# A change to a kernel

A Trainium2 kernel in Tile. Each change is traced through the code before it is run; then its result is given, and at the end why.

## The inputs

From the reference program:

~~~python
D_MODEL = 1024
BATCH = 1
SEQ = 1024
DEPTH = 2
A_HEADS = 4
A_QK_DIM = 64
A_V_DIM = 2 * A_QK_DIM
A_QK_COLS = A_HEADS * 2 * A_QK_DIM
A_WIDTH = A_HEADS * A_V_DIM
ROPE_THETA = 500000.0
ROPE_DIM = A_QK_DIM // 4
Q_BLOCK = 128
NEG_INF = -1e30
C_WIDTH = 512
CONV_WIDTH = 3
R_HEADS = 4
R_QK_DIM = 64
R_V_DIM = 2 * R_QK_DIM
R_QK_COLS = R_HEADS * R_QK_DIM
R_WIDTH = R_HEADS * R_V_DIM
R_CHUNK = 128
RET_THETA = 10000.0
N_BRANCH = 3
BRANCH_WIDTH = 512
EPS = 1e-6
SPLIT_SIZES = (A_QK_COLS, A_QK_COLS, A_WIDTH, A_WIDTH,
               C_WIDTH, C_WIDTH, C_WIDTH, C_WIDTH,
               R_QK_COLS, R_QK_COLS, R_WIDTH, R_WIDTH,
               N_BRANCH * D_MODEL)
IN_COLS = sum(SPLIT_SIZES)
D_MIX = D_MODEL
CONV_WIDTH_2 = D_MIX // 4
CONV_GROUPS = 4
CONV_K = 31
MLA_HEADS = 8
MLA_NOPE = 64
MLA_ROPE = 32
MLA_QK = MLA_NOPE + MLA_ROPE
MLA_V = 64
MLA_WIDTH = MLA_HEADS * MLA_V
Q_LORA = 768
KV_LORA = 256
ROPE_THETA_2 = 10000.0
SG_HEADS = 4
SG_CHUNK = 128
def setup_inputs(seed=0):
    out = dict(first_inputs(seed))
    for name, value in second_inputs(seed + 1).items():
        if name != "x":
            out[name + "_2"] = value
    return out
def setup_inputs(seed=0):
    import zlib
    import numpy as np
    out = dict(_drawn_inputs(seed))
    spreads = {}
    factors = {'attn_subln_g': 8.0,
     'final_norm_g': 3.452,
     'conv_b_2': 4.823,
     'conv_ln_g_2': 35.232,
     'conv_ln_b_2': 64.0,
     'conv_pw_b_2': 45.36,
     'q_norm_g_2': 4.593,
     'qk_q_g_2': 5.279,
     'qk_k_g_2': 4.459,
     'sg_ln_g_2': 64.0,
     'sg_ln_b_2': 200.0,
     'sg_b_2': 6.468,
     'branch_norm_g_2': 5.282}
    for name, (base, spread) in spreads.items():
        noise = np.random.default_rng([zlib.crc32(name.encode()), seed]).standard_normal(out[name].shape)
        drawn = base * np.exp(spread * noise) if base else spread * noise
        out[name] = __import__('jax').numpy.asarray(drawn.astype(out[name].dtype))
    for name, factor in factors.items():
        out[name] = (out[name] * factor).astype(out[name].dtype)
    return out
~~~

## The kernel

This version passes the check below. Parts that the changes do not touch are left out, as marked.

~~~python
import math
from contextlib import ExitStack
import numpy as np
import concourse.bass as bass
import concourse.tile as tile
from concourse import mybir
from concourse._compat import with_exitstack
F32 = mybir.dt.float32
F32R = mybir.dt.float32r
I32 = mybir.dt.int32
AF = mybir.ActivationFunctionType
ALU = mybir.AluOpType
# ... lines 13 to 15 left out
P = 128
T = 1024
HW = 512
KD = 8
# ... lines 20 to 29 left out
PLAN = {
# ... lines 31 to 41 left out
}
WA = [
    [2, 0.7, 0.5, 0.22, 1.25, 2.5, 4, 5, 0, 9.8, 1.4, 8.82, 1, 3.25, 2.75, 2.5, 4.9, 2.81, 6.3, 5.6, 1, 2.5, 0.5, 0.5],
    [1, 0.69, 0.35, 0, 2, 3, 2.5, 2.25, 0, 2.7, 0, 4.15, 0, 1.5, 5.4, 2.5, 2.95, 4, 9, 1.38, 2, 0, 5.88, 0],
    [2, 0.98, 1, 0.17, 2, 7, 2, 5, 0, 0, 0, 6.3, 2.05, 2, 2.5, 2.95, 3.5, 2.4, 4.15, 4, 0, 1.7, 1, 6.97],
    [2, 1.4, 3, 0, 1.4, 2.8, 4, 2.8, 0, 10.5, 1, 4.91, 1.05, 2, 1.75, 2.5, 3.5, 4, 3.15, 4, 1.7, 1, 1.2, 4.42],
]
WR = [
    [1, 1.35, 1, 2, 1, 1, 0.95, 1, 2],
    [1.2, 1, 0.5, 2.8, 1.7, 0.7, 1, 1, 1],
# ... lines 52 to 60 stand in the diff
    def __init__(self, ctx, tc):
        self.ctx, self.tc, self.nc = ctx, tc, tc.nc
        self.n = self.j = 0
        self.hp = ctx.enter_context(tc.tile_pool(name="hp", bufs=1))
        self.wp = ctx.enter_context(tc.tile_pool(name="wp", bufs=3))
        self.rp = ctx.enter_context(tc.tile_pool(name="rp", bufs=2))
        self.dp = ctx.enter_context(tc.tile_pool(name="dp", bufs=1, space=DRAM))
        self.pj = ctx.enter_context(tc.tile_pool(name="pj", bufs=1, space=PSUM))
        self.pb = ctx.enter_context(tc.tile_pool(name="pb", bufs=4, space=PSUM))
        self.pm = ctx.enter_context(tc.tile_pool(name="pm", bufs=2, space=PSUM))
# ... lines 71 to 75 left out
    def t(self, pool, tag, shape, dt=F32, bufs=None):
        kw = {} if bufs is None else {"bufs": bufs}
        return pool.tile(shape, dt, tag=tag, name=self.uid(tag), **kw)
    def reserve(self, pool, tags):
        for tag, shape, dt, bufs in tags:
# ... lines 81 to 94 left out
    def dram(self, shape, s="d"):
        u = self.uid(s)
        return self.dp.tile(shape, F32, tag=u, name=u)
    def psj(self, i=None):
        self.j = 1 - self.j if i is None else i
# ... lines 100 to 104 left out
    def scores(self, nk, p, mask, m, products):
        for i, n0 in enumerate(range(0, nk, HW)):
# ... lines 107 to 109 left out
            self.nc.vector.tensor_tensor_reduce(
                out=p[:, n0:n1], in0=ps, in1=mask[:, HW + P + n0 - n1:] if n1 == nk else mask[:, 0:HW], scale=1.0,
                scalar=m[:, i - 1:i] if i else 3.0e38, op0=ALU.add, op1=ALU.min, accum_out=m[:, i:i + 1])
        return m[:, i:i + 1]
    def hi(self, out, x, scale=1.0):
        if isinstance(scale, float) and scale == 1.0:
            self.nc.scalar.activation(out, x, AF.Copy)
        else:
            self.nc.scalar.activation(out, x, AF.Copy, scale=scale)
    def lo(self, out, x, hi, scale=None, eng=None):
        eng = eng or self.nc.vector
        if scale is None:
            eng.tensor_tensor(out=out, in0=x, in1=hi.bitcast(F32), op=ALU.subtract)
        else:
            eng.scalar_tensor_tensor(out=out, in0=x, scalar=scale, in1=hi.bitcast(F32),
                                     op0=ALU.mult, op1=ALU.subtract)
    def split(self, pool, src, shape, tags, bufs=None, eng=None):
        raw = self.t(pool, tags[2], shape, F32, 2)
        self.nc.sync.dma_start(out=raw, in_=src)
# ... lines 129 to 133 left out
    def weights(self, src, cols, eng=None):
        raw = self.t(self.wp, "wr", [P, 1024], F32, WB[0])[:, :cols]
        self.nc.sync.dma_start(out=raw, in_=src)
        h = self.t(self.wp, "wh", [P, 1024], F32R, WB[1])[:, :cols]
        l = self.t(self.wp, "wl", [P, 1024], F32R, WB[2])[:, :cols]
        self.hi(h, raw)
        self.lo(l, raw, h, eng=eng or self.nc.gpsimd)
        return h, l
# ... lines 142 to 146 left out
    def unit(self, w, H, half, nk=KD, out=None):
        wh, wl = w
        ps = self.psj() if out is None else out
        for k in range(nk):
            s = slice(k * P, (k + 1) * P)
            hh, hl = H[half][k]
            self.mm3(ps, wh[:, s], wl[:, s], hh, hl, k == 0, k == nk - 1)
        return ps
    def units(self, ws, H, half):
        pss = [self.psj() if i < 2 and half == 0 else self.psb() for i in range(len(ws))]
        for k, i in [(k, i) for k in range(KD) for i in range(len(ws))]:
            s = slice(k * P, (k + 1) * P)
            self.mm3(pss[i], ws[i][0][:, s], ws[i][1][:, s], *H[half][k], k == 0, k == KD - 1)
        return pss
    def pair_weights(self, src0, src1, cols, pool):
        v, n = self.nc.vector, cols // 2
        raws = [self.t(self.wp, "wr", [P, 1024], F32, WB[0])[:, :cols], self.t(pool, "wr1", [P, 1024], F32, 2)[:, :cols]]
        for raw, src in zip(raws, (src0, src1)):
            self.nc.sync.dma_start(out=raw, in_=src)
        a11, a12, a21, a22 = (raw[:, i * n:(i + 1) * n] for raw in raws for i in range(2))
        ss = self.t(pool, "ss", [P, 1024], F32, 2)[:, :cols]
        s4 = self.t(pool, "s4", [P, HW], F32, 2)[:, :n]
        s2, s3 = ss[:, :n], ss[:, n:]
        v.tensor_tensor(out=s3, in0=a11, in1=a21, op=ALU.subtract)
        v.tensor_tensor(out=a21, in0=a21, in1=a22, op=ALU.add)
        v.tensor_tensor(out=s2, in0=a21, in1=a11, op=ALU.subtract)
        v.tensor_tensor(out=s4, in0=a12, in1=s2, op=ALU.subtract)
        out = []
        for x in (raws[0], ss, raws[1], s4):
            if x is s4:
                h, l = (self.t(pool, y, [P, HW], F32R, 2)[:, :n] for y in ("w4h", "w4l"))
            else:
                h = self.t(self.wp, "wh", [P, 1024], F32R, WB[1])[:, :cols]
                l = self.t(self.wp, "wl", [P, 1024], F32R, WB[2])[:, :cols]
            self.hi(h, x)
            self.lo(l, x, h, eng=self.nc.gpsimd)
            out.append((h, l))
        return out
    def product(self, ps, w, off, B, onto=False):
        for k, (bh, bl) in enumerate(B):
            s = slice(off + k * P, off + (k + 1) * P)
            self.mm3(ps, w[0][:, s], w[1][:, s], bh, bl, not onto and k == 0, k == len(B) - 1, skip_group_check=onto)
    def seven(self, ws, B, pool, use):
        w0, w23, w1, w4 = ws
        v, n = self.nc.vector, len(B["11"]) * P
        def add(out, ps, x):
            v.tensor_tensor(out=out, in0=ps, in1=x, op=ALU.add)
        X, Y = self.psb(), self.psj()
        m, u, c21 = (self.t(pool, x, [P, HW], F32, 2) for x in ("m", "u3", "c21"))
        self.product(X, w0, 0, B["11"])
        self.nc.scalar.activation(m, X, AF.Copy)
        self.product(Y, w23, 0, B["t2"])
        add(m, Y, m)
        self.product(X, w0, n, B["21"], True)
        use(0, 0, X)
        Z = self.psb()
        self.product(Z, w23, n, B["t3"])
        add(u, Z, m)
        V = self.psb()
        self.product(V, w1, 0, B["t1"])
        add(u, V, u)
        use(1, 1, u)
        self.product(Z, w1, n, B["t4"], True)
        add(c21, Z, m)
        use(1, 0, c21)
        self.product(V, w4, 0, B["22"], True)
        add(m, V, m)
        use(0, 1, m)
# ... lines 215 to 217 left out
    def rsqrt(self, m, shape, pool=None, key=""):
# ... lines 219 to 221 left out
        y = self.t(pool, "rsy" + key, sh)
        t = self.t(pool, "rst" + key, sh, bufs=1)
        q = self.t(pool, "rsq" + key, sh, bufs=1)
# ... lines 225 to 237 left out
    def square_add(self, acc, x, pool, tag="sqa", scale=1.0, bufs=1):
        sq = self.t(pool, tag if acc is None else "sq", [P, HW], bufs=1 if acc is None else bufs)
        self.nc.scalar.activation(sq, x, AF.Square, scale=scale)
        if acc is None:
# ... lines 242 to 244 left out
    def token_means(self, accs, n):
        ps = self.psm((P, 4 * len(accs)))
        for i, acc in enumerate(accs):
# ... lines 248 to 253 left out
    def spread(self, r):
        pr = self.psm((P, 4, P))
        for j in range(4):
            self.nc.tensor.transpose(pr[:, j, :], r[:, j:j + 1].to_broadcast([P, P]), self.ident)
        return pr.rearrange("p a b -> p (a b)")
# ... lines 259 to 262 left out
    def norm_to_h(self, xs, half, gain, pool, r, H):
        for k in range(KD):
            hh, hl = self.htile(half, k)
            h = self.t(pool, "hf", [P, HW], bufs=2)
            self.nc.vector.scalar_tensor_tensor(out=h, in0=xs[k], scalar=gain[:, k:k + 1], in1=r,
# ... lines 268 to 280 left out
    def stack(self, pool, x, tags, scale=None):
# ... lines 282 to 284 left out
        self.hi(a[u], x[u], scale or 1.0)
        self.hi(b[d], x[d], scale or 1.0)
        self.lo(a[d], x[u], a[u], scale)
        self.lo(b[u], x[d], b[d], scale)
# ... lines 289 to 305 left out
class Background:
    def __init__(self, c, load, H):
        self.c, self.load, self.H = c, load, H
        self.jobs, self.cur, self.w, self.left = [], None, None, 0
    def add(self, u, use):
        self.jobs.append((u, use))
        self.left += 8
    def one(self, u, use):
        w = self.w or self.load(u)
        self.w = self.load(self.jobs[0][0]) if self.jobs else None
        for f in range(2):
            ps = self.c.psj()
            for k in range(KD):
                ks = slice(k * P, (k + 1) * P)
                self.c.mm3(ps, w[0][:, ks], w[1][:, ks], *self.H[f][k], k == 0, k == KD - 1)
                if k == KD - 1:
                    use(f, ps)
                if k % 2:
                    yield
    def step(self, n):
        for _ in range(min(n, self.left)):
            if self.cur is None or next(self.cur, self) is self:
                self.cur = self.one(*self.jobs.pop(0))
                next(self.cur)
            self.left -= 1
    def between(self, stages, keep=0):
        total, weight, n, done = self.left - keep, sum(w for _, w in stages), 0, 0
        for what, w in stages:
            what()
# ... lines 335 to 338 left out
def block1_layer(c, a, l, H, rest, last):
    nc = c.nc
    v, g, s = nc.vector, nc.gpsimd, nc.scalar
    lam_init = 0.8 - 0.6 * math.exp(-0.3 * l)
    vec = c.vec1[l]
    spill = {}
    UP, DN = slice(0, 64), slice(64, 128)
    def load_unit(u):
        return c.weights(a["w1"][l, u], 1024)
    def manual():
# ... lines 349 to 364 stand in the diff
            ps = c.psm((P, 4, P))
            for j in range(m):
                nc.tensor.transpose(ps[:, j, :], src[:, (j0 + j) * P:(j0 + j + 1) * P], c.ident)
            c.hi(dst_hi[:, j0:j0 + m], ps[:, :m])
            c.lo(dst_lo[:, j0:j0 + m], ps[:, :m], dst_hi[:, j0:j0 + m])
    def store(o, key):
        spill[key] = []
        for f in range(2):
            d = c.dram([P, HW], "sp")
            nc.sync.dma_start(out=d, in_=o[:, fsl(f)])
            spill[key].append(d)
    def conv(pc, i):
        u0 = 16 + 4 * i
        ts = {}
        def values(f, ps):
            if f == 0:
                ts["u"] = c.t(pc, "u", [P, T + 2])
                g.memset(ts["u"][:, 0:2], 0.0)
            c.hi(ts["u"][:, 2 + f * HW:2 + (f + 1) * HW], ps)
        def gate_c(f, ps):
# ... lines 385 to 387 left out
            if f:
                y = ts["y"] = c.t(pc, "y", [P, T])
# ... lines 390 to 394 left out
        def gate_b(f, ps):
            y = ts["y"]
            v.tensor_tensor(out=y[:, fsl(f)], in0=ps, in1=y[:, fsl(f)], op=ALU.mult)
        def gate_z(f, ps):
            y = ts["y"]
            th = c.t(pc, "cth", [P, HW])
            s.activation(th, ps, AF.Tanh, scale=0.5)
            v.scalar_tensor_tensor(out=th, in0=th, scalar=1.0, in1=ps, op0=ALU.add, op1=ALU.mult)
            v.scalar_tensor_tensor(out=y[:, fsl(f)], in0=y[:, fsl(f)], scalar=0.5, in1=th, op0=ALU.mult, op1=ALU.mult)
            if f:
                store(y, (1, i))
        for j, use in enumerate((values, gate_c, gate_b, gate_z)):
            convs.append((u0 + j, use))
    convs = []
# ... lines 409 to 415 stand in the diff
            for f in range(2):
                s.activation(sq[f], o[:, fsl(f)], AF.Square)
            m = c.token_means(sq, 128)
            v.tensor_scalar(out=m, in0=m, scalar1=EPS, scalar2=None, op0=ALU.add)
            r.append(c.rsqrt(m, (P, 8)))
        def norm(f):
# ... lines 422 to 428 stand in the diff
    bg = Background(c, load_unit, H)
    with c.scope("C") as pc:
        with c.scope("A") as pa:
            CA = c.t(pa, "CA", [P, T]); nc.sync.dma_start(out=CA, in_=a["ropeA"][0])
            SA = c.t(pa, "SA", [P, T]); nc.sync.dma_start(out=SA, in_=a["ropeA"][1])
            mk = c.t(pa, "mk", [P, HW + P]); nc.sync.dma_start(out=mk, in_=a["mask"])
            lp = c.t(pc, "cth", [P, HW])[:, 0:256]
            nc.sync.dma_start(out=lp, in_=a["lam"][l:l + 1, :].to_broadcast([P, 256]))
            lj = c.t(pa, "lj", [P, 64])
            le = c.t(pa, "le", [P, 2])
            for i in range(2):
                v.tensor_tensor_reduce(out=lj, in0=lp[:, i * 128:i * 128 + 64], in1=lp[:, i * 128 + 64:i * 128 + 128],
                                       scale=1.0, scalar=0.0, op0=ALU.mult, op1=ALU.add, accum_out=le[:, i:i + 1])
# ... lines 442 to 445 left out
            gs = c.t(pa, "gs", [P, 1])
            v.tensor_scalar(out=gs, in0=vec[:, 8:9], scalar1=1.0 - lam_init, scalar2=0.5, op0=ALU.mult, op1=ALU.mult)
            maskA = [i + 8 if i < 8 else (i - 8 if i < 16 else i) for i in range(32)]
            raw = {}
            def proj(h, between=None):
                raw[h] = [None] * 3
                def use(i):
                    def evac(f, ps):
                        if f == 0:
                            raw[h][i] = c.t(pa, ("qr", "kr", "vr")[i], [P, T])
                        c.hi(raw[h][i][:, fsl(f)], ps)
                        if i < 2:
                            c.shuffle_add(pa, raw[h][i], CA, SA, f, maskA)
                    return evac
                if between is None:
                    for i in range(3):
                        bg.add(4 * h + i, use(i))
                    return
                with c.tc.high_priority(offset=FIRST_W * (l == 0)):
                    ws = [load_unit(4 * h + i) for i in range(3)]
                for f in range(2):
                    for i, ps in enumerate(c.units(ws, H, f)):
                        use(i)(f, ps)
                    if f == 0:
                        between()
            def prepare(pz, h):
                q, k, _ = raw[h]
                return c.stack(pz, q, ("q0", "q1"), -0.125), c.dup(pz, k, ("k0", "k1"), lows)
            def attend(pz, h, qs, ks, fin, nxt):
                vh = c.t(pz, "vh", [P, 8, P], F32R)
                vl = c.t(pz, "vl", [P, 8, P], F32R)
                pt, ws, o = {}, {}, []
                def scores(b):
                    nk = (b + 1) * P
                    sm = c.t(pz, "sm", [P, 6], bufs=4)
                    bq = slice(b * P, (b + 1) * P)
                    ps_ = []
                    for cc in range(2):
# ... lines 484 to 486 left out
                        p = c.t(pz, "pq"[cc], [P, T], bufs=2 - cc)
                        low = c.scores(nk, p, mk, sm[:, 2 + 2 * cc:4 + 2 * cc], products)
                        s.activation(p[:, :nk], p[:, :nk], AF.Exp, bias=low, scale=-1.0, accum_out=sm[:, cc:cc + 1])
                        ps_.append(p)
                    rs = c.t(pz, "rs", [P, 3], bufs=4)
# ... lines 492 to 497 left out
                def turned(b):
                    if b % 2 == 0:
                        ws[b // 2] = [c.t(pz, x, [P, 8, 256], F32R) for x in ("wth", "wtl")]
                    wh, wl = ws[b // 2]
                    off = (b % 2) * P
                    transposes(pt.pop(b), b + 1, wh[:, :, off:off + P], wl[:, :, off:off + P])
                def values(j):
                    if j == 0:
                        o.append(c.t(pz, "o", [P, T]))
                    wh, wl = ws.pop(j)
                    po = c.psm((P, 256))
                    nb = 2 * j + 2
                    for kb in range(nb):
                        cs = slice(0, 256) if kb < nb - 1 else slice(P, 256)
                        c.mm3(po[:, cs], vh[:, kb, :], vl[:, kb, :], wh[:, kb, cs], wl[:, kb, cs], kb == 0, kb == nb - 1)
                    s.activation(o[0][:, j * 256:(j + 1) * 256], po, AF.Copy)
                fin = list(fin)
                stages = [(lambda: transposes(raw.pop(h)[2], 8, vh, vl), WA[h][0])]
                if fin:
                    stages.append((fin.pop(0), WA[h][1]))
                for b in range(8):
                    stages.append((lambda b=b: scores(b), WA[h][4 + b]))
                    if b == 7:
                        stages.append((nxt, 0))
# ... lines 522 to 525 left out
                    if fin and b:
                        stages.append((fin.pop(0), WA[h][1 + b]))
                stages += [(lambda: turned(7), WA[h][19]), (lambda: values(3), WA[h][23])]
                return stages, o
            for i in range(4):
                conv(pc, i)
            with manual():
                proj(0, rest)
            with c.scope("AZ") as pz, manual():
                lows = c.padded(pz, ("kl0", "kl1"))
                qk, fin = [prepare(pz, 0)], ()
                for h in range(4):
                    if h in (0, 3):
                        more(CONVS[h])
                    if h == 0:
# ... lines 541 to 554 stand in the diff
        with c.scope("R") as pr, manual():
            CR = c.t(pr, "CR", [P, T]); nc.sync.dma_start(out=CR, in_=a["ropeR"][0])
            SR = c.t(pr, "SR", [P, T]); nc.sync.dma_start(out=SR, in_=a["ropeR"][1])
            m01 = c.t(pr, "m01", [P, P]); nc.sync.dma_start(out=m01, in_=a["m01"])
            xi = c.t(pr, "xi", [P, 4, P]); nc.sync.dma_start(out=xi, in_=a["xi"])
            vsc = c.t(pr, "vsc", [P, 4]); nc.sync.dma_start(out=vsc, in_=a["vsc"])
            maskR = [(i + 16) % 32 for i in range(32)]
            lows = c.padded(pr, ("ql0", "ql1"))
            base = 32
            raw = {}
            def pack(pair):
                def use(x, tag, scale):
                    def evac(f, ps):
                        if f == 0:
                            raw[x] = c.t(pr, tag, [P, T])
                        c.hi(raw[x][:, fsl(f)], ps, scale)
                        c.shuffle_add(pr, raw[x], CR, SR, f, maskR)
                    return evac
                bg.add(base + 6 * pair, use("q", "qr", 1.0))
                bg.add(base + 6 * pair + 1, use("k", "kr", 0.125))
            def values(h):
                def use(f, ps):
                    if f == 0:
                        raw["v"] = c.t(pr, "vr", [P, T])
                    c.hi(raw["v"][:, fsl(f)], ps)
                bg.add(base + 6 * (h // 2) + 2 + 2 * (h % 2), use)
            def prepare():
                return c.dup(pr, raw["q"], ("q0", "q1"), lows), c.stack(pr, raw["k"], ("k0", "k1"))
            def keys():
                kt = [c.t(pr, x, [P, 8, P], F32R) for x in ("kth", "ktl")]
                transposes(raw["k"], 8, *kt)
                return kt
            def retain(h, qk, kt, fin):
# ... lines 588 to 591 left out
                vh = c.t(pr, "vh", [P, 8, P], F32R)
                vl = c.t(pr, "vl", [P, 8, P], F32R)
                st = c.t(pr, "st", [P, 7, P], F32R)
                sps, o = {}, c.t(pr, "o", [P, T], bufs=2)
                def turned(j0):
# ... lines 597 to 599 left out
                    s.activation(vh[:, j0:j0 + 4], ps, AF.Copy, scale=vsc[:, h:h + 1])
                    v.scalar_tensor_tensor(out=vl[:, j0:j0 + 4], in0=ps, scalar=vsc[:, h:h + 1],
                                           in1=vh[:, j0:j0 + 4].bitcast(F32), op0=ALU.mult, op1=ALU.subtract)
                def scores(f):
# ... lines 604 to 608 left out
                    sf = c.t(pr, "sqf", [P, HW], bufs=2).rearrange("p (a b) -> p a b", a=4)
                    v.tensor_tensor(out=sf, in0=ps, in1=m01[:, None, :].to_broadcast([P, 4, P]), op=ALU.mult)
                    sh_ = c.t(pr, "shi", [P, 4, P], F32R, bufs=2)
                    sl_ = c.t(pr, "slo", [P, 4, P], F32R, bufs=2)
# ... lines 613 to 615 left out
                def states():
# ... lines 617 to 620 left out
                    acc = c.t(pr, "acc", [64, 7, P])
# ... lines 622 to 627 left out
                def result(f):
# ... lines 629 to 637 left out
                    v.tensor_tensor(out=o[:, fsl(f)].rearrange("p (j q) -> p j q", j=4), in0=po,
                                    in1=xi[:, h:h + 1, :].to_broadcast([P, 4, P]), op=ALU.mult)
                fin = list(fin) or [lambda: None] * 3
                def values_turned():
                    turned(0)
                    turned(4)
                order = [values_turned, fin[0], fin[1], states, lambda: scores(0), lambda: scores(1),
                         fin[2], lambda: result(0), lambda: result(1)]
                return list(zip(order, WR[h])), o
            pack(0)
            values(0)
            bg.step(bg.left - 8)
            qk, fin = prepare(), ()
            bg.step(6)
# ... lines 652 to 666 stand in the diff
                    kt = keys()
                    bg.step(2)
            bg.between([(st, 1) for st in fin], KEEP[5])
        with manual():
            bg.step(KEEP[5])
    gsp = {}
    M = [[None] * KD for _ in range(2)]
    with c.scope("G") as pg:
        def slot(nm, k):
            return tuple(c.t(pg, f"{nm}{x}_{k}", [P, HW], F32R) for x in "hl")
        c.reserve(pg, [("gs", [P, HW], F32, 2), ("br", [P, HW], F32, 2), ("sc", [P, HW], F32, 2)])
        with c.scope("GS") as pq, manual():
            c.reserve(pq, [("t1", [P, HW], F32, 4), ("ss", [P, 1024], F32, 2), ("wr1", [P, 1024], F32, 2),
                           ("s4", [P, HW], F32, 2)])
            def gate(u, f, src, dst=None):
                dst = c.t(pg, "gs", [P, HW], bufs=2) if dst is None else dst
                s.activation(dst, src, AF.Tanh, scale=0.5)
                gsp[u, f] = c.dram([P, HW], "sg")
                nc.sync.dma_start(out=gsp[u, f], in_=dst)
            def split(x, hl, eng):
# ... lines 687 to 694 stand in the diff
            for k in range(4):
                b12, b11, b22 = (c.t(pq, x, [P, HW], F32, 2) for x in ("m", "u3", "c21"))
                b21 = c.t(pg, "sc", [P, HW], bufs=2)
                for x, (f, kk) in ((b12, (1, k)), (b22, (1, k + 4)), (b11, (0, k)), (b21, (0, k + 4))):
                    hh, hl = H[f][kk]
                    v.tensor_tensor(out=x, in0=hh.bitcast(F32), in1=hl.bitcast(F32), op=ALU.add)
                t1.append(c.t(pq, "t1", [P, HW], F32, 4))
                v.tensor_tensor(out=b22, in0=b22, in1=b12, op=ALU.subtract)
                B["t3"].append(split(b22, slot("t3", k), v))
                v.tensor_tensor(out=t1[k], in0=b12, in1=b11, op=ALU.subtract)
                v.tensor_tensor(out=b11, in0=b22, in1=b11, op=ALU.add)
                B["t2"].append(split(b11, slot("t2", k), v))
                v.tensor_tensor(out=b21, in0=b21, in1=b11, op=ALU.subtract)
                B["t4"].append(split(b21, slot("t4", k), v))
            for u in range(4):
                ws0.append(load_unit(45 + u) if u < 3 else None)
# ... lines 711 to 722 stand in the diff
                      (lambda k: slot("t4", k), lambda k: slot("t2", k)))[br]
            out = []
            for f in range(2):
                out.append([])
                for i in range(4):
                    raw = c.t(pg, "br", [P, HW], bufs=2)
                    nc.sync.dma_start(out=raw, in_=spill[br, i][f])
                    hl = places[f](i)
                    c.hi(hl[0], raw)
                    c.lo(hl[1], raw, hl[0])
                    out[f].append(hl)
# ... lines 734 to 747 stand in the diff
                    ps = c.psb()
                    c.product(ps, (wh, wl), 0, B[f])
                    if br == 0:
                        merged[f, d] = c.t(pq, f"mg{f}_{d}", [P, HW])
                        v.scalar_tensor_tensor(out=merged[f, d], in0=gt[f], scalar=1.0, in1=ps, op0=ALU.add, op1=ALU.mult)
                    else:
                        mt = merged[f, d]
                        v.scalar_tensor_tensor(out=gt[f], in0=gt[f], scalar=1.0, in1=ps, op0=ALU.add, op1=ALU.mult)
                        v.tensor_tensor(out=mt, in0=mt, in1=gt[f], op=ALU.add)
                if d == KD - 1 and br < 2:
                    B = Bn
            for f in range(2):
                for d in range(KD):
                    mh, ml = c.htile(f, d)
                    c.hi(mh, merged[f, d], 0.5)
                    c.lo(ml, merged[f, d], mh, 0.5)
                    M[f][d] = (mh, ml)
    Hn = [[], []]
    def spread_norm(f, xs, accs, pw):
# ... lines 767 to 775 left out
        for d in range(KD):
            v.scalar_tensor_tensor(out=xs[d], in0=xs[d], scalar=c.fing[:, d:d + 1], in1=r1, op0=ALU.mult, op1=ALU.mult)
            c.xres[f][d] = c.dram([P, HW], "xr")
# ... lines 779 to 781 left out
    def outputs(pl):
        with c.scope("W") as pw:
            late = iter(())
            for f in range(2):
                xs, accs = [], [None] * (2 if last else 1)
                for d in range(KD):
                    w = c.weights(a["wo1"][l, d], 1024)
# ... lines 789 to 796 left out
                    if not last:
                        c.xres[f][d] = c.dram([P, HW], "xr")
# ... lines 799 to 807 left out
def rope_tm(c, pool, x, out, tab):
    v = c.nc.vector
    A, B, C, D = (c.t(pool, "rope" + k, [P, 8, 16]) for k in "abcd")
    for i, (o, k) in enumerate(((A, 0), (B, 1), (C, 0), (D, 1))):
        v.tensor_tensor(out=o, in0=x[:, :, 16 * k:16 * k + 16], in1=tab[:, i], op=ALU.mult)
    v.tensor_tensor(out=out[:, :, 0:16], in0=A, in1=B, op=ALU.subtract)
    v.tensor_tensor(out=out[:, :, 16:32], in0=C, in1=D, op=ALU.add)
def block2_layer(c, a, l, H, rest, out):
# ... lines 816 to 820 left out
    ysp = [[None] * KD for _ in range(2)]
    qsp, ksp, vsp = [], [], []
    csp, mixed = [], [[], []]
    M = [[None] * KD for _ in range(2)]
    def load_unit(u, eng=None):
        return c.weights(a["w2"][l, u], 1024, eng)
    def fsl(f):
        return slice(f * HW, (f + 1) * HW)
    def store(x, shape, s_):
        d = c.dram(shape, s_)
        nc.sync.dma_start(out=d, in_=x)
        return d
    def gelu2(x, t_):
# ... lines 834 to 836 left out
        s.activation(t_, t_, AF.Tanh, scale=GC)
        v.scalar_tensor_tensor(out=t_, in0=t_, scalar=1.0, in1=x, op0=ALU.add, op1=ALU.mult)
    def tm3(ps, sh, sl, wh, wl, first, last_):
        nc.tensor.matmul(ps, sh, wh, start=first, stop=False)
        nc.tensor.matmul(ps, sh, wl, start=False, stop=False)
        nc.tensor.matmul(ps, sl, wh, start=False, stop=last_)
# ... lines 843 to 845 left out
    def out_unit(f, d, x, wide=False):
        wh, wl = c.weights(a["wo2"][l, d], 1024)
        nc.sync.dma_start(out=x, in_=c.xres[f][d])
        ps = c.psb() if wide else c.psj()
        order = ORDER
        for k in order:
            ks = slice(k * P, (k + 1) * P)
            c.mm3(ps, wh[:, ks], wl[:, ks], M[f][k][0], M[f][k][1], k == order[0], k == order[-1])
# ... lines 854 to 856 left out
        if last:
            nc.sync.dma_start(out=out[:, d, fsl(f)], in_=x)
# ... lines 859 to 861 left out
    def run(*gens):
        gens = list(gens)
        while gens:
            gens = [g_ for g_ in gens if next(g_, True) is None]
    with c.scope("Z") as pz, c.scope("L") as pl:
        c.reserve(pz, [("zs", [P, T], F32, 1)])
        cs = c.t(pz, "zs", [P, T])[:, 0:256].rearrange("p (a t d) -> p a t d", a=2, t=8)
# ... lines 869 to 872 left out
        for o, tab in ((0, cq_), (32, ck_)):
            for i, (tr, part) in enumerate(((0, 0), (1, 1), (1, 0), (0, 1))):
# ... lines 875 to 886 left out
        def steps(ps, w, f):
            for k in range(KD):
                ks = slice(k * P, (k + 1) * P)
                hh, hl = H[f][k]
                c.mm3(ps, w[0][:, ks], w[1][:, ks], hh, hl, k == 0, k == KD - 1)
                if k % 2 and k < KD - 1:
                    yield
        def silu2(u, pool, tag, bank=None):
            w = load_unit(u)
            z = c.t(pool, tag, [P, T])
            for f in range(2):
                ps = c.psj(bank)
                for _ in steps(ps, w, f):
                    yield z
                th = c.t(pl, "th", [P, HW])
                s.activation(th, ps, AF.Tanh, scale=0.5)
                v.scalar_tensor_tensor(out=z[:, fsl(f)], in0=th, scalar=1.0, in1=ps, op0=ALU.add, op1=ALU.mult)
                yield z
        def gating(i, bank=None):
            z = None
            for z in silu2(4 + i, pz, "zs", bank):
                yield
            w = load_unit(6 + i)
            for f in range(2):
                mt = c.t(pl, "mx", [P, HW])
                for k, m in enumerate(mixed[f]):
# ... lines 913 to 917 left out
                g.tensor_tensor(out=gu, in0=gu, in1=z[:, fsl(f)], op=ALU.mult)
# ... lines 919 to 921 left out
        c.reserve(pl, [("th", [P, HW], F32, 1), ("mx", [P, HW], F32, 1), ("gu", [P, HW], F32, 1)])
        with c.scope("CC") as pcc, c.scope("CV") as pv, c.tc.manual_schedule(engines={mybir.EngineType.PE}):
            cwh = c.t(pv, "cwh", [P, 62])
            v.tensor_scalar(out=cwh, in0=vec[:, 8:70], scalar1=0.5, scalar2=None, op0=ALU.mult)
            def latent_part(i, gcol, acc, res, f, ps):
# ... lines 927 to 930 left out
                sq = c.t(pv, "cth", [P, HW], bufs=2) if i == 5 else c.t(pcc, "lsq" if i else f"la{f}", [P, HW])
# ... lines 932 to 938 left out
                s.activation(ch[:, fsl(f)], ps, AF.Copy, scale=gn)
                v.scalar_tensor_tensor(out=cl[:, fsl(f)], in0=ps, scalar=gn, in1=ch[:, fsl(f)].bitcast(F32),
# ... lines 941 to 946 left out
            def token_rstd(acc, width, key):
                ps = c.psm((P, 8))
                for t_ in range(8):
                    for i, x in enumerate(acc[t_ // 4]):
                        nc.tensor.matmul(ps[:, t_:t_ + 1], x[:, (t_ % 4) * P:(t_ % 4 + 1) * P], c.ones[:, 0:1],
                                         start=i == 0, stop=i == len(acc[0]) - 1)
                m = c.t(pcc, "lm" + key, [P, 8])
                v.tensor_scalar(out=m, in0=ps, scalar1=1.0 / width, scalar2=EPS, op0=ALU.mult, op1=ALU.add)
                return c.rsqrt(m, (P, 8), pcc, key)
            def glu_part(ths, ps):
                th = c.t(pv, "cth", [P, HW], bufs=2)
                s.activation(th, ps, AF.Tanh, scale=0.5)
                ths.append(th)
# ... lines 960 to 988 left out
            ws = [load_unit(u) for u in (0, 8, 9)]
            for f in range(2):
                ps = c.units(ws, H, f)
# ... lines 992 to 998 left out
            with c.scope("S") as pg:
                wk = []
                for k0, k1 in ((0, 3), (3, 6), (6, 8)):
                    wk.append((k0, k1, c.weights(a["w2t"][l, :, k0 * 288:k1 * 288], (k1 - k0) * 288)))
                sgh = c.t(pg, "sgh", [P, 4, P], F32R)
                sgl = c.t(pg, "sgl", [P, 4, P], F32R)
                sgr = c.t(pg, "mt", [P, 2, 2, P]).rearrange("p a b t -> p (a b) t")
                nc.sync.dma_start(out=sgr, in_=a["sgT"][l])
                m01 = c.t(pg, "m01", [P, P]); nc.sync.dma_start(out=m01, in_=a["m01"])
                bs = c.t(pg, "bs", [P, 2, P])
# ... lines 1009 to 1021 left out
                kx = c.t(pg, "kx", [P, 8, 32])
                def mix(t0, vh, vl):
                    mt = c.t(pg, "mt", [P, 2, 2, P])
# ... lines 1025 to 1035 left out
                    d = c.dram([2, P, 256], "mx")
                    nc.sync.dma_start(out=d.rearrange("i p t -> p i t"), in_=mt.rearrange("p i j t -> p i (j t)"))
                    mixed[t0 // 4].append(d)
                todo = []
                for t0 in range(0, 8, 2):
                    vt = c.t(pg, "vt", [P, 2, 256], bufs=2)
                    for j in range(2):
# ... lines 1043 to 1045 left out
                        for k0, k1, (wh, wl) in wk:
                            for k in range(k0, k1):
                                ws = slice((k - k0) * 288, (k - k0 + 1) * 288)
                                hh, hl = H[f][k]
                                tm3(ps[:, :288], hh[:, b], hl[:, b], wh[:, ws], wl[:, ws], k == 0, k == KD - 1)
                        s.activation(vt[:, j], ps[:, :256], AF.Copy)
                        s.activation(kx[:, t_], ps[:, 256:288], AF.Copy)
                    gt = c.t(pv, "cth", [P, HW], bufs=2).rearrange("p (j d) -> p j d", j=2)
                    gelu2(vt, gt)
                    st = c.t(pg, "st", [P, 4], bufs=2)
                    for j in range(2):
                        s.activation(gt[:, j], gt[:, j], AF.Copy, scale=0.5, accum_out=st[:, j:j + 1])
                    v.tensor_scalar(out=st[:, 0:2], in0=st[:, 0:2], scalar1=1.0 / 256, scalar2=None, op0=ALU.mult)
                    for j in range(2):
                        v.tensor_scalar(out=gt[:, j], in0=gt[:, j], scalar1=st[:, j:j + 1], scalar2=None, op0=ALU.subtract)
                        s.activation(vt[:, j], gt[:, j], AF.Square, accum_out=st[:, 2 + j:3 + j])
                    v.tensor_scalar(out=st[:, 2:4], in0=st[:, 2:4], scalar1=1.0 / 256, scalar2=EPS, op0=ALU.mult, op1=ALU.add)
                    r = c.rsqrt(st[:, 2:4], (P, 2), pg, "s")
                    vh = c.t(pg, "vh", [P, 2, 256], F32R, bufs=3)
                    vl = c.t(pg, "vl", [P, 2, 256], F32R, bufs=3)
                    for j in range(2):
                        c.hi(vh[:, j], gt[:, j], r[:, j:j + 1])
                        c.lo(vl[:, j], gt[:, j], vh[:, j], r[:, j:j + 1])
                    todo.append((t0, vh, vl))
                sq = c.t(pg, "mt", [P, 2, 2, P])[:, 0].rearrange("p j (a b) -> p (j a) b", b=32)
                s.activation(sq, kx, AF.Square)
                v.tensor_reduce(out=ssr, in_=sq, axis=AX.X, op=ALU.add)
                rope_tm(c, pg, kx, kr, ck_)
                acc, cq = [None, None], []
                for i in range(2):
                    for _ in latent(10, i, 78, acc, cq):
                        mix(*todo.pop(0))
            with c.scope("V") as pvf, c.scope("M") as pm:
                def keys(j):
                    wh, wl = c.weights(a["wukv"][l, j], 1024)
# ... lines 1081 to 1083 left out
                    for t_ in range(8):
                        ps = c.psj()
                        b = slice(t_ * P, (t_ + 1) * P)
                        for k in range(2):
                            ws = slice(k * HW, (k + 1) * HW)
                            tm3(ps, ckv[k][0][:, b], ckv[k][1][:, b], wh[:, ws], wl[:, ws], k == 0, k == 1)
                        rt = rk[:, t_:t_ + 1]
                        s.activation(kf[:, :, t_, 0:64], ps[:, 0:256].rearrange("p (h d) -> p h d", h=4), AF.Copy, scale=rt)
                        s.activation(vf[:, :, t_, :], ps[:, 256:512].rearrange("p (h d) -> p h d", h=4), AF.Copy, scale=rt)
# ... lines 1093 to 1109 left out
                def queries(j, rq):
                    wk = [c.weights(a["wuq"][l, j, :, k0 * 768:(k0 + 1) * 768], 768) for k0 in range(3)]
                    qf = c.t(pm, "qkf", [P, 4, 8, 96])
                    ss = c.t(pm, "ss", [P, 8, 4])
                    for t0 in range(0, 8, 4):
                        pss = [c.psb((P, 384)) for _ in range(4)]
                        for kk in range(3):
                            wh, wl = wk[kk]
                            for j4 in range(4):
                                ps = pss[j4]
                                b = slice((t0 + j4) * P, (t0 + j4 + 1) * P)
                                for k2 in range(2):
                                    k = 2 * kk + k2
                                    ws = slice(k2 * 384, (k2 + 1) * 384)
                                    tm3(ps, cq[k][0][:, b], cq[k][1][:, b], wh[:, ws], wl[:, ws], k == 0, k == 5)
                        for j4 in range(4):
                            t_ = t0 + j4
                            ps = pss[j4]
                            s.activation(qf[:, :, t_, :], ps.rearrange("p (h d) -> p h d", h=4), AF.Copy,
                                         scale=rq[:, t_:t_ + 1])
# ... lines 1130 to 1174 left out
        with c.scope("T") as pt:
# ... lines 1176 to 1186 left out
            def gate_mla(i, f):
# ... lines 1188 to 1190 left out
                th = c.t(pl, "th", [P, HW])
                s.activation(th, ps, AF.Tanh, scale=0.5)
                z = c.t(pt, "zm", [P, HW], bufs=3)
                v.scalar_tensor_tensor(out=z, in0=th, scalar=1.0, in1=ps, op0=ALU.add, op1=ALU.mult)
                szm[i, f] = z
                yield
            def gates(f):
                for i in range(4):
                    yield from gate_mla(i, f)
            def conv_gate():
                for o in range(2):
                    for szc[o] in silu2(16 + o, pt if o else pz, "zc1" if o else "zs"):
                        yield
            def squares(xs, scale, acc=None, eng=v):
                for x in xs:
                    sq = c.t(pt, "sqa" if acc is None else "sq", [P, HW])
                    s.activation(sq, x, AF.Square, scale=scale)
                    if acc is None:
# ... lines 1209 to 1219 left out
            def spread(r):
                pr = c.psb()
                for j in range(4):
                    nc.tensor.transpose(pr[:, j * P:(j + 1) * P], r[:, j:j + 1].to_broadcast([P, P]), c.ident)
                return pr
            def conv_tail(f):
                xs = [c.t(pt, f"cx{i}", [P, HW]) for i in range(2)]
                for i in range(2):
                    nc.sync.dma_start(out=xs[i], in_=csp[i][:, fsl(f)])
# ... lines 1229 to 1241 left out
                for i in range(2):
                    v.tensor_tensor(out=xs[i], in0=xs[i], in1=r, op=ALU.mult)
                    th = c.t(pl, "th", [P, HW])
                    s.activation(th, xs[i], AF.Tanh, scale=lnh[:, i:i + 1], bias=lnh[:, 2 + i:3 + i])
                    s.activation(xs[i], xs[i], AF.Identity, scale=lnh[:, i:i + 1], bias=lnh[:, 2 + i:3 + i])
                    v.scalar_tensor_tensor(out=xs[i], in0=th, scalar=1.0, in1=xs[i], op0=ALU.add, op1=ALU.mult)
# ... lines 1248 to 1251 left out
                wh, wl = c.weights(a["wpw"][l], 512)
                yield
                for o in range(2):
                    ps = c.psb()
                    for k in range(2):
                        ws = slice((2 * o + k) * P, (2 * o + k + 1) * P)
                        c.mm3(ps, wh[:, ws], wl[:, ws], S[k][0], S[k][1], k == 0, k == 1)
                    v.scalar_tensor_tensor(out=szc[o][:, fsl(f)], in0=ps, scalar=vec[:, 76 + o:77 + o],
                                           in1=szc[o][:, fsl(f)], op0=ALU.add, op1=ALU.mult)
                    ysp[f][o] = store(szc[o][:, fsl(f)], [P, HW], "yc")
# ... lines 1262 to 1289 left out
            def mla_done(i, f):
                y = yt[i]
                pr = c.psb()
# ... lines 1293 to 1360 left out
            def transposed(st, bl):
                if bl % 2 == 0:
                    st["w"] = c.t(pt, "wth", [P, 8, 256], F32R), c.t(pt, "wtl", [P, 8, 256], F32R)
                wh, wl = st["w"]
# ... lines 1365 to 1372 left out
            def values(st, j):
                wh, wl = st["w"]
# ... lines 1375 to 1393 left out
            todo = sorted(((t, steps_of[k]) for k, ts in PLAN.items() for t in ts if t > -2), key=lambda x: x[0])
# ... lines 1395 to 1481 left out
def tile_kernel(ctx, tc, a, out, stop=99):
# ... lines 1483 to 1495 left out
    H = [[], []]
# ... lines 1497 to 1537 left out
def tables():
# ... lines 1539 to 1542 left out
    C = np.ones((P, T), f)
# ... lines 1544 to 1578 left out
def layout(i):
    n = {k: np.asarray(x) for k, x in i.items()}
    A = tables()
# ... lines 1582 to 1638 left out
~~~

## The check

Each version is built for the chip and then run in the instruction-level simulator with its race detector on. The run must end, and the outputs must be finite and agree with the reference within bounds. A version can fail by a data race, a semaphore race, a deadlock, NaN or inf, wrong values, a read of memory that it has not written, or a refusal by the build. The simulator fills memory that was never written with NaN and refuses most reads of bytes that still belong to an earlier tile. Tile gives a tile its slot at its first write; tiles of one tag take their slots in the order in which the code first writes them, while other ready work may be reordered; a deadlock over slots is found when the kernel is built.

## Change 1, to the kernel above

~~~diff
--- before.py
+++ after.py
@@ -52,9 +52,9 @@
     [3, 1, 0.5, 0, 1.33, 2.75, 1, 1, 5.42],
     [1, 1.6, 1, 2, 3.5, 1.68, 0.5, 1, 2],
 ]
-CONVS = (2, 2, 3, 5, 0, 0, 1, 3)
+CONVS = (2, 2, 3, 5, 1, 0, 1, 2)
 FIRST_W = 100
-KEEP = (10, 0, 17, 2, 18, 8, 6)
+KEEP = (10, 0, 17, 2, 8, 0, 6)
 RSQRT_SEED = 0x5F3759DF
 R_LOG_G = [math.log(1.0 - 2.0 ** (-5 - h)) for h in range(4)]
 class Core:
@@ -349,16 +349,6 @@
         return c.tc.manual_schedule(engines={mybir.EngineType.PE})
     def fsl(f):
         return slice(f * HW, (f + 1) * HW)
-    def silu2(u, out_pool, bufs=1):
-        out = []
-        def use(f, ps):
-            if f == 0:
-                out.append(c.t(out_pool, "sz", [P, T], bufs=bufs))
-            th = c.t(pc, "cth", [P, HW])
-            s.activation(th, ps, AF.Tanh, scale=0.5)
-            v.scalar_tensor_tensor(out=out[0][:, fsl(f)], in0=th, scalar=1.0, in1=ps, op0=ALU.add, op1=ALU.mult)
-        bg.add(u, use)
-        return out
     def transposes(src, n, dst_hi, dst_lo):
         for j0 in range(0, n, 4):
             m = min(4, n - j0)
@@ -409,7 +399,7 @@
     def more(n):
         for _ in range(n):
             bg.add(*convs.pop(0))
-    def finish(pool, o, sz, gain, key):
+    def finish(pool, o, gain, key):
         r = []
         def means():
             sq = [c.t(pool, "sqf", [P, HW], bufs=2) for _ in range(2)]
@@ -422,7 +412,6 @@
             of = o[:, fsl(f)]
             v.scalar_tensor_tensor(out=of, in0=of, scalar=gain, in1=c.spread(r[0][:, 4 * f:4 * f + 4]),
                                    op0=ALU.mult, op1=ALU.mult)
-            v.tensor_tensor(out=of, in0=of, in1=sz[0][:, fsl(f)], op=ALU.mult)
             if f:
                 store(o, key)
         return means, lambda: norm(0), lambda: norm(1)
@@ -541,14 +530,11 @@
                         bg.step(KEEP[6])
                     if h < 3:
                         proj(h + 1)
-                    sz = silu2(4 * h + 3, pz)
                     if h in (1, 2):
                         more(CONVS[h])
-                    if h == 3:
-                        bg.jobs.insert(-3, bg.jobs.pop())
                     stages, o = attend(pz, h, *qk.pop(), fin, lambda: h < 3 and qk.append(prepare(pz, h + 1)))
                     bg.between(stages, KEEP[0] if h == 3 else 0)
-                    fin = finish(pz, o[0], sz, gs, (0, h))
+                    fin = finish(pz, o[0], gs, (0, h))
                 bg.between([(st, 1) for st in fin], KEEP[1])
         with manual():
             bg.step(KEEP[2])
@@ -652,15 +638,14 @@
             kt = keys()
             bg.step(2)
             for h in range(4):
+                if h == 1:
+                    pack(1)
                 if h < 3:
                     values(h + 1)
-                if h == 1:
-                    pack(1)
-                sz = silu2(base + 6 * (h // 2) + 3 + 2 * (h % 2), pr, 2)
                 more(CONVS[4 + h])
                 stages, o = retain(h, qk, kt, fin)
                 bg.between(stages, (0, KEEP[3], 0, KEEP[4])[h])
-                fin = finish(pr, o, sz, 0.5, (2, h))
+                fin = finish(pr, o, 0.5, (2, h))
                 if h == 1:
                     qk = prepare()
                     bg.step(KEEP[3] - 2)
@@ -687,8 +672,25 @@
                 c.hi(hl[0], x)
                 c.lo(hl[1], x, hl[0], eng=eng)
                 return hl
-            def pair(j):
-                return c.pair_weights(a["w1"][l, 44 + 2 * j], a["w1"][l, 45 + 2 * j], 1024, pq)
+            def pair(us):
+                return c.pair_weights(*(a["w1"][l, u[0]] for u in us), 1024, pq)
+            def silu(key, f, src):
+                th, o = c.t(pg, "sc", [P, HW], bufs=2), c.t(pg, "br", [P, HW], bufs=2)
+                nc.sync.dma_start(out=o, in_=spill[key][f])
+                s.activation(th, src, AF.Tanh, scale=0.5)
+                v.scalar_tensor_tensor(out=th, in0=th, scalar=1.0, in1=src, op0=ALU.add, op1=ALU.mult)
+                v.tensor_tensor(out=o, in0=o, in1=th, op=ALU.mult)
+                spill[key][f] = c.dram([P, HW], "sp")
+                nc.sync.dma_start(out=spill[key][f], in_=o)
+            def use(i, f, x):
+                u, what = us[i]
+                if what is None:
+                    gate(u - 44, f, x, None if (i, f) == (0, 0) else x)
+                else:
+                    silu(what, f, x)
+            todo = [((4 * h + 3, (0, h)), (4 * h + 7, (0, h + 1))) for h in (0, 2)]
+            todo += [((35 + 6 * p, (2, 2 * p)), (37 + 6 * p, (2, 2 * p + 1))) for p in range(2)]
+            todo += [((u, None), (u + 1, None)) for u in range(48, 68, 2)]
             ws0 = [load_unit(44)]
             B = {"11": H[0][:4], "21": H[0][4:], "22": H[1][4:], "t1": [], "t2": [], "t3": [], "t4": []}
             t1 = []
@@ -711,12 +713,12 @@
                 for f in range(2):
                     gate(u, f, c.unit(ws0[u], H, f))
                 if u == 2:
-                    nxt = pair(2)
+                    nxt = pair(todo[0])
             for k in range(4):
                 B["t1"].append(split(t1[k], c.htile(1, k), v))
-            for j in range(2, 12):
-                ws, nxt = nxt, pair(j + 1) if j < 11 else None
-                c.seven(ws, B, pq, lambda i, f, x: gate(2 * j + i, f, x, None if (i, f) == (0, 0) else x))
+            for j, us in enumerate(todo):
+                ws, nxt = nxt, pair(todo[j + 1]) if j + 1 < len(todo) else None
+                c.seven(ws, B, pq, use)
         def branch(br):
             places = ((lambda k: c.htile(0, k), lambda k: slot("t2", k)),
                       (lambda k: c.htile(0, 4 + k), lambda k: slot("t3", k)),
@@ -734,14 +736,17 @@
             return out
         with c.scope("GM") as pq, manual():
             c.reserve(pq, [("gt", [P, HW], F32, 4)])
-            merged, nxt, B = {}, c.weights(a["wb"][l, 0, 0], 512), branch(0)
-            for br, d in [(br, d) for br in range(3) for d in range(KD)]:
+            def gates(n):
                 gt = [c.t(pq, "gt", [P, HW], bufs=4) for _ in range(2)]
                 for f in range(2):
-                    nc.sync.dma_start(out=gt[f], in_=gsp[8 * br + d, f])
-                (wh, wl), n = nxt, KD * br + d + 1
+                    nc.sync.dma_start(out=gt[f], in_=gsp[n, f])
+                return gt
+            merged, nxt, gnx = {}, c.weights(a["wb"][l, 0, 0], 512), gates(0)
+            B = branch(0)
+            for br, d in [(br, d) for br in range(3) for d in range(KD)]:
+                (wh, wl), gt, n = nxt, gnx, KD * br + d + 1
                 if n < 3 * KD:
-                    nxt = c.weights(a["wb"][l, n // KD, n % KD], 512)
+                    nxt, gnx = c.weights(a["wb"][l, n // KD, n % KD], 512), gates(n)
                 if d == 3 and br < 2:
                     Bn = branch(br + 1)
                 for f in range(2):
~~~

### Trace

1. Hunks in order.
 - `CONVS` and `KEEP` change background job counts.
 - `silu2` is removed (tag `sz` in `pz`/`pr`, `cth` in `pc`).
 - `finish` loses `sz`, so `o` is spilled ungated.
 - The A loop drops one job per head and the `jobs.insert`.
 - The R loop moves `pack(1)` before `values(2)`.
 - GS: `pair` takes unit pairs; new `silu` uses tags `sc` and `br` and new DRAM tiles; `todo` has fourteen entries.
 - GM: `gates(n)` prefetches `gt` one trip ahead.

2. Conv jobs. Four convs of four jobs give 16. `CONVS` gives 2+2+3+5 = 12 in A and 1+0+1+2 = 4 in R. All 16 are queued, so every `spill[1, i]` gets written, provided the queue drains (steps 3 and 4).

3. A section: each job is 8 steps (yields at k = 1, 3, 5, 7 for two halves), and `use` runs just before the last yield of a half.
 - h=0: `more(2)` gives 16, step 6 leaves 10, `proj(1)` adds 24, total 34 (42 before).
 - Does `nxt`, that is `prepare(1)`, run before q and k are evacuated? They finish at step 10+16 = 26 of 34; before it was 26 of 42, and `WA` was not retuned.
 - `WA[0]` weights: transposes 2, scores 32.77, entries 12 to 19 sum to 29.11, entries 20 to 23 sum to 4.5, total 68.38.
 - Lines 522 to 525, which place `turned` and `values`, and lines 335 to 338, which do the stepping, are left out. `values(j)` needs `turned(2j+1)`, and `turned(7)` and `values(3)` follow the loop.
 - If `turned(b-1)` follows `scores(b)`, the weight through `scores(7)` is 2+32.77+17.21 plus 3.5 to 4 of values, 55.5 to 56. Proportional stepping gives 34·0.811 = 27.6 or more, so at least 27 against the needed 26.
 - The margin is thin, and it rests on that placement; the printed weights do not show a failure.
 - h=1: `proj(2)` comes first, 16 of 40 needed. h=2: 16 of 48. h=3 has no `nxt`; 40 queued, 10 kept.
 - The fin `between` with `KEEP[1]` = 0 drains those 10, so `bg.step(KEEP[2])` finds `left` 0 and does nothing.

4. R section.
 - Start: 24 queued, 16 stepped (q, k done), `prepare`, 6, `keys`, 2: `v` done, left 0.
 - h=0: `values(1)` 8 plus one conv job 8, keep 0. `values_turned` is the first stage, so `raw["v"]` is read before the new `vr` replaces it.
 - h=1: `pack(1)` 16, then `values(2)` 8, total 24, keep 2. 22 steps run; q and k need 16, so `prepare()` reads complete tiles. `bg.step(0)`, `keys()`, `bg.step(2)` then finishes `v` at step 24, before h=2 transposes it.
 - Does early `pack(1)` destroy data that `retain(1)` needs? `retain` receives `qk` and `kt`, copies in `q0,q1,k0,k1,kth,ktl`, which `pack` does not write. Its lines 588 to 591 and most of 617 to 637 are among those left out.
 - h=2: 8+8, drained. h=3: 16, keep 8; the fin stages with `KEEP[5]` = 0 drain 8. The last `bg.step(0)` has nothing left over.
 - Prefetch: `self.w` belongs to `jobs[0]`, and additions are appended at the end only, since the insert is gone. No mismatch.

5. `finish`: `norm(f)` scales `of` in place; `store` at f=1 writes both halves. The removed multiply was the only reader of `sz`. Keys (0,h) and (2,h) for h = 0 to 3 exist before G; (2,3) is written by the last fin stages.

6. Unit indices.
 - Old A gate units `4h+3`: 3, 7, 11, 15. `todo`: (3,7) for h=0 with keys (0,0),(0,1); (11,15) for h=2 with (0,2),(0,3).
 - Old R: `32+6(h//2)+3+2(h%2)` = 35, 37, 41, 43. `todo`: p=0 gives 35, 37; p=1 gives 41, 43, with keys (2,0) to (2,3).
 - Gates: 48 to 67, `gate(u - 44)` = 4 to 23; units 44 to 47 give 0 to 3. All 24 `gsp` unit indices exist.
 - `us` in `use` is the enclosing loop variable. `c.seven` calls `use` immediately, so it holds the current pair; `pair` has its own parameter `us`.

7. `seven` for silu pairs, first trip. `use(0,0,X)` delivers unit 0, half 0 (a11·B11 + a12·B21); `(1,1,u)`, `(1,0,c21)` and `(0,1,m)` are the other three, all complete sums when used. `B` holds H sums and differences; `H[1][:4]` is overwritten by `t1` only after the four plain `c.unit` gates, and no later reader wants plain `H[1][0..3]`.

8. `silu` operands.
 - Tanh on ScalarE reads `src`, PSUM for X. The next `scalar_tensor_tensor` reads `th` in SBUF and `src`: one PSUM input, legal by the Trainium skill's PSUM page. It depends on `th`, so the two engines do not meet in the bank. The last multiply is SBUF by SBUF on whole 128-partition tiles.
 - Arithmetic: (tanh(z/2)+1)·z·o, with the 0.5 in `gs` and in gain 0.5. It equals the old product.
 - `spill[key][f]` is read by DMA into `o` before the entry is replaced by a fresh DRAM tile; `branch(br)` later reads the new one under `spill[br, i][f]`. Tile orders both DMA pairs by the DRAM tiles.

9. Can slots of `sc` and `br` (two each) or the PSUM banks lock?
 - `th_n` needs the multiply of n-2; `o_n` needs the store of n-2. Both depend on earlier items only. X, Z and V of one trip take three of four `pb` slots; X is freed by the second vector read, which waits on tanh and the `sc` slot, not on a later matmul. No cycle forms.
 - `b21` used `sc` before, and its readers precede the first pair. `br` in `branch` comes after the last `silu`. Both tags are already reserved with this shape, so space does not grow there; `sz` disappears.

10. GM prefetch.
 - `gates(0)` before `branch(0)` loads `gsp[0, f]`. Trip 0: `gt` = gates(0), n=1, loads gates(1): four slots full. Trip 1: gates(2) takes the slots of gates(0), whose last readers are in trip 0.
 - Middle, br=1, d=3: n=12, gates(12); the current is 11 = 8+3. Last trip: n=24, no load, `gt` = gates(23).
 - Indices match the old `8 * br + d`. The in-place write to `gt[f]` for br > 0 precedes the release. `branch(br + 1)` at d=3 shares no tag with `gt`.

11. Weighing. No fault is found on the printed lines. The riskiest new access is `prepare(1)` in head 0 reading q and k with 26 of 34 steps needed; it closes through the weights of `WA[0]`, about 27 steps by then, subject to hidden placement. The next is `silu` reading the spill, closed by `store(o, key)` in `norm(1)`. The forecast is a pass.

Verdict before the run: it passes the check (chance of passing: 86 in 100).

### Result

The version passed the check. It also gave the right result on a Trainium2 chip.

## Why change 1 passed

A near version read memory that it had not written, or went out of bounds:

~~~text
RuntimeError: Attempt to read data for sbuf tensor kr_797_4291 (id: 514) accessed memory that's potentially conflicting with
  - kr_704_3623 (line 78, id: 455)
~~~

From that version to this one:

~~~diff
--- before.py
+++ after.py
@@ -639,8 +639,8 @@
             bg.step(2)
             for h in range(4):
+                if h == 1:
+                    pack(1)
                 if h < 3:
                     values(h + 1)
-                if h == 1:
-                    pack(1)
                 more(CONVS[4 + h])
                 stages, o = retain(h, qk, kt, fin)
~~~

The place that the swapped lines decide is `qk = prepare()` after head 1 of the R loop, which runs once `bg.between(stages, (0, KEEP[3], 0, KEEP[4])[h])` has left `KEEP[3]` = 2 steps undone. Background jobs run in the order queued, eight steps each, and a job evacuates its halves at its fourth and eighth steps. The rule comes from the code: q and k must be the jobs finished by then.

Here `pack(1)` comes first: q takes steps 1 to 8, k 9 to 16, v 17 to 24. If `between` runs 22 of 24 (its stepping lines are partly left out), q and k are complete and only v is unfinished; `bg.step(2)` after `keys()` completes it.

The near version queues v first, so k takes steps 17 to 24. At 22 only `kr`'s first half is written, and `c.stack(pr, raw["k"], ("k0", "k1"))` reads both. The message fits: a read of `kr_797_4291` met bytes still belonging to the earlier `kr_704_3623`. It names no reading instruction, so `stack` is the likely one.

The earlier passing kernel had v first too, but `silu2` queued another job behind k: 30 of 32 steps ran, and k needed 24.

The trace in hindsight. Step 4 decided it: "22 steps run; q and k need 16, so `prepare()` reads complete tiles", which recounts correctly. It did not say that the reversed order would need 24.

Step 9 has one false phrase: "X is freed by the second vector read". X has a single VectorE reader, the `scalar_tensor_tensor` in `silu`; its other readers are ScalarE's Copy into `m` and the Tanh. The conclusion on slots stands.

Step 3 rested on left-out lines for the placement of `turned` and `values` and for the stepping; its sums (68.38 in all, 34·0.811 = 27.6) recount. The result settles its doubt about head 0 and step 4's about the unseen lines of `retain`, for this version.

To carry over. When a job is removed or reordered in a background queue that stops a fixed number of steps early, count which job those last steps belong to, and check that no tile it has yet to evacuate is read right after the stop.
